# Start-up phase of the block kernel: filler transposes on the tensor engine, the arrival signal of the first modulation weights, and the order of the first operand work on the scalar engine

A Trainium2 kernel in raw Bass, reviewed for correctness before it was run.

## The reference

~~~python
import jax, jax.numpy as jnp
from jax import lax
import numpy as np
D_MODEL = 2048
BATCH = 1
SEQ = 512
DEPTH = 1
CHUNK = 64
Q_BLOCK = 128
D_MIX = D_MODEL
FOX_WIDTH = D_MIX // 2
GLA_WIDTH = D_MIX - FOX_WIDTH
FOX_HEAD_DIM = 128
FOX_HEADS = FOX_WIDTH // FOX_HEAD_DIM
GLA_HEADS = 4
GLA_DV = GLA_WIDTH // GLA_HEADS
GLA_DK = GLA_DV // 2
GLA_KEY_WIDTH = GLA_HEADS * GLA_DK
GLA_GATE_RANK = 16
GLA_GATE_TEMP = 16.0
D_FF = 4 * D_MODEL
N_MOD = 6
EPS = 1e-6
IN_SIZES = (FOX_WIDTH, FOX_WIDTH, FOX_WIDTH, FOX_HEADS,
            GLA_KEY_WIDTH, GLA_KEY_WIDTH, GLA_WIDTH, GLA_GATE_RANK, GLA_WIDTH)
IN_OFFSETS = tuple(int(o) for o in np.cumsum(IN_SIZES)[:-1])
D_IN_PROJ = int(sum(IN_SIZES))
kernel_name = "hymba_fox_gla_sandwich_adaln_block"
def rmsnorm(x, g):
    xf = x.astype(jnp.float32)
    y = xf * lax.rsqrt(jnp.mean(xf * xf, axis=-1, keepdims=True) + EPS)
    return (y * g.astype(jnp.float32)).astype(x.dtype)
def head_rmsnorm(x, g):
    xf = x.astype(jnp.float32)
    y = xf * lax.rsqrt(jnp.mean(xf * xf, axis=-1, keepdims=True) + EPS)
    return (y * g.astype(jnp.float32)).astype(x.dtype)
def forgetting_attention(q, k, v, log_f):
    s = q.shape[1]
    scale = FOX_HEAD_DIM ** -0.5
    cum = jnp.transpose(jnp.cumsum(log_f, axis=1), (0, 2, 1))
    neg = jnp.finfo(jnp.float32).min
    outs = []
    for i in range(s // Q_BLOCK):
        q0, q1 = i * Q_BLOCK, (i + 1) * Q_BLOCK
        qb, kb, vb = q[:, q0:q1], k[:, :q1], v[:, :q1]
        logits = jnp.einsum('bqhd,bkhd->bhqk', qb, kb,
                            preferred_element_type=jnp.float32) * scale
        bias = cum[:, :, q0:q1, None] - cum[:, :, None, :q1]
        q_pos = jnp.arange(q0, q1)[:, None]
        k_pos = jnp.arange(q1)[None, :]
        logits = jnp.where(q_pos >= k_pos, logits + bias, neg)
        p = jax.nn.softmax(logits, axis=-1)
        outs.append(jnp.einsum('bhqk,bkhd->bqhd', p.astype(vb.dtype), vb))
    return jnp.concatenate(outs, axis=1)
def gla_chunk_causal(q, k, v, log_a):
    b, s, h, dk = q.shape
    dv = v.shape[-1]
    nc = s // CHUNK
    qc = q.reshape(b, nc, CHUNK, h, dk).astype(jnp.float32) * (dk ** -0.5)
    kc = k.reshape(b, nc, CHUNK, h, dk).astype(jnp.float32)
    vc = v.reshape(b, nc, CHUNK, h, dv).astype(jnp.float32)
    la = log_a.reshape(b, nc, CHUNK, h, dk)
    cum = jnp.cumsum(la, axis=2)
    total = cum[:, :, -1]
    k_dec = kc * jnp.exp(total[:, :, None] - cum)
    u = jnp.einsum('bnchk,bnchv->nbhkv', k_dec, vc)
    decay = jnp.transpose(jnp.exp(total), (1, 0, 2, 3))
    def step(state, inp):
        d_n, u_n = inp
        state = d_n[..., None] * state + u_n
        return state, state
    init = jnp.zeros((b, h, dk, dv), jnp.float32)
    _, states = lax.scan(step, init, (decay, u))
    o = jnp.einsum('bnchk,nbhkv->bnchv', qc, states)
    return o.reshape(b, s, h, dv).astype(v.dtype)
def token_mixer(h, w_in, b_fgate, w_gla_a2, b_gla_a2, g_fox_out, g_gla_out, w_out):
    b, s, _ = h.shape
    proj = h @ w_in
    fq, fk, fv, ff, gq, gk, gv, ga, gr = jnp.split(proj, IN_OFFSETS, axis=-1)
    log_f = jax.nn.log_sigmoid((ff + b_fgate).astype(jnp.float32))
    fox = forgetting_attention(fq.reshape(b, s, FOX_HEADS, FOX_HEAD_DIM),
                               fk.reshape(b, s, FOX_HEADS, FOX_HEAD_DIM),
                               fv.reshape(b, s, FOX_HEADS, FOX_HEAD_DIM), log_f)
    fox = head_rmsnorm(fox, g_fox_out).reshape(b, s, FOX_WIDTH)
    log_a = jax.nn.log_sigmoid((ga @ w_gla_a2 + b_gla_a2).astype(jnp.float32)) / GLA_GATE_TEMP
    gla = gla_chunk_causal(gq.reshape(b, s, GLA_HEADS, GLA_DK),
                           gk.reshape(b, s, GLA_HEADS, GLA_DK),
                           gv.reshape(b, s, GLA_HEADS, GLA_DV),
                           log_a.reshape(b, s, GLA_HEADS, GLA_DK))
    gla = head_rmsnorm(gla, g_gla_out).reshape(b, s, GLA_WIDTH) * jax.nn.silu(gr)
    return jnp.concatenate([fox, gla], axis=-1) @ w_out
def squared_relu_mlp(h, w_mlp_in, w_mlp_out):
    return jnp.square(jax.nn.relu(h @ w_mlp_in)) @ w_mlp_out
def setup_inputs(seed: int = 0) -> dict:
    key = jax.random.key(seed)
    ks = jax.random.split(key, 20)
    nrm = lambda k, shape, s: jax.random.normal(k, shape, jnp.float32) * s
    gain = lambda k, shape: 1.0 + nrm(k, shape, 0.02)
    L = DEPTH
    return {
        "x": nrm(ks[0], (BATCH, SEQ, D_MODEL), 1.0),
        "c": nrm(ks[1], (BATCH, D_MODEL), 1.0),
        "w_ada": nrm(ks[2], (L, D_MODEL, N_MOD * D_MODEL), 0.5 * D_MODEL ** -0.5),
        "b_ada": nrm(ks[3], (L, N_MOD * D_MODEL), 0.02),
        "g_pre_mix": gain(ks[4], (L, D_MODEL)),
        "g_post_mix": gain(ks[5], (L, D_MODEL)),
        "w_in": nrm(ks[6], (L, D_MODEL, D_IN_PROJ), D_MODEL ** -0.5),
        "b_fgate": 2.0 + nrm(ks[7], (L, FOX_HEADS), 0.1),
        "w_gla_a2": nrm(ks[8], (L, GLA_GATE_RANK, GLA_KEY_WIDTH), GLA_GATE_RANK ** -0.5),
        "b_gla_a2": nrm(ks[9], (L, GLA_KEY_WIDTH), 0.02),
        "g_fox_out": gain(ks[10], (L, FOX_HEADS, FOX_HEAD_DIM)),
        "g_gla_out": gain(ks[11], (L, GLA_HEADS, GLA_DV)),
        "w_out": nrm(ks[12], (L, D_MIX, D_MODEL), D_MIX ** -0.5),
        "g_pre_mlp": gain(ks[13], (L, D_MODEL)),
        "g_post_mlp": gain(ks[14], (L, D_MODEL)),
        "w_mlp_in": nrm(ks[15], (L, D_MODEL, D_FF), D_MODEL ** -0.5),
        "w_mlp_out": nrm(ks[16], (L, D_FF, D_MODEL), D_FF ** -0.5),
    }
def reference(x, c, w_ada, b_ada, g_pre_mix, g_post_mix, w_in, b_fgate, w_gla_a2,
              b_gla_a2, g_fox_out, g_gla_out, w_out, g_pre_mlp, g_post_mlp,
              w_mlp_in, w_mlp_out):
    c_act = jax.nn.silu(c)
    for i in range(DEPTH):
        mod = (c_act @ w_ada[i] + b_ada[i])[:, None, :]
        shift_m, scale_m, gate_m, shift_f, scale_f, gate_f = jnp.split(mod, N_MOD, axis=-1)
        h = rmsnorm(x, g_pre_mix[i]) * (1.0 + scale_m) + shift_m
        y = token_mixer(h, w_in[i], b_fgate[i], w_gla_a2[i], b_gla_a2[i],
                        g_fox_out[i], g_gla_out[i], w_out[i])
        x = x + gate_m * rmsnorm(y, g_post_mix[i])
        h = rmsnorm(x, g_pre_mlp[i]) * (1.0 + scale_f) + shift_f
        y = squared_relu_mlp(h, w_mlp_in[i], w_mlp_out[i])
        x = x + gate_f * rmsnorm(y, g_post_mlp[i])
    return x
_drawn_inputs = setup_inputs
def setup_inputs(seed=0):
    import zlib
    import numpy as np
    out = dict(_drawn_inputs(seed))
    spreads = {}
    factors = {'g_pre_mix': 6.624,
     'g_post_mix': 21.421,
     'b_fgate': 6.149,
     'b_gla_a2': 8.0,
     'g_fox_out': 200.0,
     'g_gla_out': 70.855,
     'g_pre_mlp': 84.828,
     'g_post_mlp': 106.097}
    for name, (base, spread) in spreads.items():
        noise = np.random.default_rng([zlib.crc32(name.encode()), seed]).standard_normal(out[name].shape)
        drawn = base * np.exp(spread * noise) if base else spread * noise
        out[name] = __import__('jax').numpy.asarray(drawn.astype(out[name].dtype))
    for name, factor in factors.items():
        out[name] = (out[name] * factor).astype(out[name].dtype)
    return out
~~~

## The kernel before

This version passed the check below.

Parts that the change does not touch are left out, as marked.

~~~python
from contextlib import ExitStack
import numpy as np
import concourse.bass as bass
from concourse import mybir
F32 = mybir.dt.float32
F32R = mybir.dt.float32r
ALU = mybir.AluOpType
ACT = mybir.ActivationFunctionType
AX_X = mybir.AxisListType.X
P = 128
KIB = 1024
def build_block(nc, x, c, w_ada, b_ada, g_pre_mix, g_post_mix, w_in, b_fgate, w_gla_a2, b_gla_a2,
                g_fox_out, g_gla_out, w_out, g_pre_mlp, g_post_mlp, w_mlp_in, w_mlp_out, out):
    _, SEQ, D = x.shape
    KT = D // P
    TB = SEQ // P
    FOX_HEADS, FOX_DIM = g_fox_out.shape[1:]
    GLA_HEADS, GLA_DV = g_gla_out.shape[1:]
    RANK, GLA_KEYS = w_gla_a2.shape[1:]
    GLA_DK = GLA_KEYS // GLA_HEADS
    FOX_WIDTH = FOX_HEADS * FOX_DIM
    GLA_WIDTH = GLA_HEADS * GLA_DV
    D_FF = w_mlp_in.shape[2]
    CHUNK = 64
    NCH = SEQ // CHUNK
    EPS = 1e-6
    GATE_TEMP = 16.0
    MASKED = float(np.finfo(np.float32).min)
    assert FOX_DIM == P and GLA_DK == P and GLA_DV == 2 * P and SEQ == 512 and KT == 16
    FF_COL = 3 * FOX_WIDTH
    GQ_COL = FF_COL + FOX_HEADS
    GK_COL = GQ_COL + GLA_KEYS
    GV_COL = GK_COL + GLA_KEYS
    GA_COL = GV_COL + GLA_WIDTH
    GR_COL = GA_COL + RANK
    TILES = 6
    FOX_GROUPS = FOX_HEADS // 2
    GROUPS = FOX_GROUPS + GLA_HEADS
    QA, QB, KA, KB, VA, VB = range(6)
    GK, GV0, GV1, GR0, GR1, GQ = range(6)
    GLA_TILES = TILES - 1
    MM_G = KT // 2
    MM_O = KT // 4
    CG = D // 512
    FBLK = 512
    FBS = D_FF // FBLK
    HALF = SEQ // 2
    M_OUT = GROUPS * MM_G
    M_MLP = M_OUT + CG * MM_O
    M_END = M_MLP + FBS * MM_O
    GROUP_DMAS = 4
    RAW_OUT = 16 * GROUP_DMAS * (GROUPS * MM_G // 2)
    RAW_MLP = RAW_OUT + 16 * (CG * MM_O // 2)
    SHIFT_M, SCALE_M, GATE_M, SHIFT_F, SCALE_F, GATE_F = [n * D for n in range(6)]
    Q_GF = 1
    S_BLOCKS = KT // 4
    M_BLOCKS = 2 * S_BLOCKS
    F_ITEMS, G_ITEMS = KT // 2, KT // 4
    AM_BLOCK = 17
    F_USED = AM_BLOCK * M_BLOCKS
    G_USED = F_USED + FOX_GROUPS * F_ITEMS
    F_IN = 32 * M_BLOCKS
    G_IN = F_IN + 32 * FOX_GROUPS * F_ITEMS // 2
    F_COL = M_BLOCKS
    G_COL = F_COL + FOX_GROUPS
# ... lines 66 to 72 left out
    with ExitStack() as ctx:
        base = 16512
        R_A = base
        R_B = R_A + 64 * KIB
        R_C = R_B + 32 * KIB
        R_G = R_C + 48 * KIB
        R_T = R_G + 12 * KIB
        R_AD = R_G + 32 * KIB
        R_GG = R_AD + 16 * KIB
        R_K = R_GG + 8 * KIB
# ... lines 83 to 92 left out
        HID_AT = (R_B, R_G)
# ... lines 94 to 110 left out
        FILL_AT = (R_C + 16 * KIB, R_C + 32 * KIB, R_C + 24 * KIB, R_C + 40 * KIB)
# ... lines 112 to 178 left out
        GATE_ROWS = (0, 32, 64)
# ... lines 180 to 196 left out
        pair = [ctx.enter_context(nc.psum_tensor(f"pair{b}", [P, 2, 512], F32)) for b in range(4)]
        bank = [pair[b // 2][:, b % 2, :] for b in range(8)]
        BA, BB = bank[6], bank[7]
        cum_dram = nc.dram_tensor("cum_scratch", (FOX_HEADS, SEQ), F32, kind="Internal").ap()
        x1_dram = nc.dram_tensor("x1_scratch", (SEQ, D), F32, kind="Internal").ap()
        x1_t = x1_dram.rearrange("(t p) d -> p t d", p=P)
        hid_dram = nc.dram_tensor("hid_scratch", (FBS - 2, P, 14, 2 * HALF), F32, kind="Internal").ap()
        def sem(name):
            return ctx.enter_context(nc.semaphore(name))
# ... lines 206 to 237 left out
        C_TR, C_EXP, C_ACT = 1, 2, 3
        rows_steps = sem("rows_steps")
        ROWS_TR, COLS_READY = 1, 2
# ... lines 241 to 249 left out
        FZ_ABS, FZ_LN, CUM_READY, CUMQ_TR, CUMQ_READY = 1, 2, 3, 4, 5
# ... lines 251 to 339 left out
        LAST = FBS - 1
        X, W, Y, Q = range(4)
        UNITS = FBS
        unit_at = [(q, dc, q) for q in range(UNITS // 2 - 2) for dc in range(2)]
        unit_at += [(6, 0, 6), (7, 0, 7), (7, 1, 7), (6, 1, 8)]
        PAIR_OF = [0, 1, 2, 3, 4, 5, 6, 7, 6]
        SETS = len(PAIR_OF)
        U_DC0 = UNITS - 3
        P1, P3, P2, P6, P7, P5, P4 = range(7)
        HID_SLOT = (0, 6, 2, 4, 5, 3, 1)
# ... lines 350 to 359 left out
        ROLE_OF_T = (B12, B22, B11, B21)
# ... lines 361 to 383 left out
            return t[:, 0:14, :].rearrange("p (l s) n -> p l s n", l=2)[:, :, q, :]
        def blocks_of(q):
            return (FBS - 2, FBS - 1) if q == 0 else (2 * q - 2, 2 * q - 1)
        def psum_of(u, p):
            if p == P2 and u == 0:
                return Q
            return {P1: X, P2: X, P3: W, P6: Y, P5: Y, P7: Q, P4: Q}[p]
        diag = v_sum[:, 0, 0:P]
        def out_psum(cg):
            return pair[(X, W)[cg // 2]][:, cg % 2, :]
        def quarters(dc):
            return y_t1[:, :, dc, :], y_t1[:, :, 2 + dc, :], y_t2[:, :, dc, :], y_t2[:, :, 2 + dc, :]
        PIECES = [(slice(h * HALF, (h + 1) * HALF), k) for h in range(2) for k in range(KT // 2)]
        PIECES += [(slice(0, SEQ), k) for k in range(KT // 2, KT)]
        N_PIECES, SECOND, N_SECOND = len(PIECES), KT // 2, KT
        def items_used(n):
            return AM_BLOCK * (n // 4) + 4 * (n % 4)
        SPLIT_UNITS = (1, 3, 5, 7)
        def gates_read(block):
            return 3 * block + 1
        def fill_read(u):
            return gates_read(u // 2) + 1 + u % 2 if u < MM_G - 1 else FILL_TILE + GLA_HEADS - 1
        FILL_TILE = gates_read(S_BLOCKS - 1) + 2
        gg_hi_done, GG_HI = fill_halves, 3 * len(SPLIT_UNITS) + 1
        gg_lo_done, GG_LO = fill_w_lo, len(SPLIT_UNITS) + 1
        ada_split, ADA_SPLIT = fill_x_lo, 2 * len(SPLIT_UNITS) + GLA_HEADS
        a2_split, A2_SPLIT = fill_x_lo, 2 * len(SPLIT_UNITS) + 1
        def halves_of(i, part):
            return 3 * i + part + 1
        def tile_count(r, b):
            return r * (TILES - 1) + b + 1
        def gla_tile_count(r, b):
            return r * (GLA_TILES - 1) + (FOX_GROUPS + b + 1)
        def group_view(t):
            return t[:, 0:2 * TILES * P].rearrange("p (k n) -> p k n", k=2)
        def gla_view(t):
            return group_view(t)[:, :, 0:GLA_TILES * P]
        def whole_view(t):
            return t[:, :]
# ... lines 423 to 426 left out
        def _(sp):
# ... lines 428 to 493 left out
            def load_f(f, i):
                sp.wait_ge(am_used, f * F_ITEMS + (F_USED + i - 1))
                for part, col in enumerate((SCALE_F, SHIFT_F)):
                    sp.dma_start(af_item[i % 2][:, :, part, :],
                                 w_ada_t[:, 2 * i:2 * i + 2, bass.ds(f * 512 + col, 512)]).then_inc(am_in[i % 2], 16)
            def load_g(h, i):
                sp.wait_ge(am_used, h * G_ITEMS + (G_USED + i - 1))
                for part in range(2):
                    k = 4 * i + 2 * part
                    sp.dma_start(ag_item[i % 2][:, 2 * part:2 * part + 2, :],
                                 w_ada_t[:, k:k + 2, bass.ds(h * 512 + GATE_M, 512)]).then_inc(am_in[i % 2], 16)
            def load_g_rows(h, dst):
                for n, (row, col) in enumerate(((b_ada, GATE_M), (g_post_mix, 0))):
# ... lines 507 to 510 left out
                    sp.dma_start(a2h[row:row + RANK, :], w_gla_a2[0, :, cols]).then_inc(a2_in, 16)
            def load_gate(q, k, col, g_post):
                load_ada(q, k * 2 * P + col, k * 2 * P + col + P)
                sp.wait_ge(ada_col, q)
                sp.dma_start(bg_bc[:, 0, :], b_ada[0:1, bass.ds(k * 2 * P + col, 2 * P)].to_broadcast([P, 2 * P]))\
                    .then_inc(bg_in, 16)
                sp.dma_start(bg_bc[:, 1, :], g_post[0:1, bass.ds(k * 2 * P, 2 * P)].to_broadcast([P, 2 * P]))\
                    .then_inc(bg_in, 16)
            def load_am(n):
                if n >= 4:
                    sp.wait_ge(am_used, items_used(n - 3))
                block, i = divmod(n, 4)
                col = (SCALE_M, SHIFT_M)[block // S_BLOCKS] + block % S_BLOCKS * 512
                for half in range(2):
                    k = 4 * i + 2 * half
                    sp.dma_start(am_item[n % 4][:, 2 * half:2 * half + 2, :], w_ada_t[:, k:k + 2, col:col + 512])\
                        .then_inc(am_in[n % 4], 16)
            def load_x(t):
                sp.dma_start(x_raw[:, t, :], x_t[:, t, :]).then_inc(x_in[t], 16)
            def load_wm(block):
                if block == 0:
                    sp.wait_ge(wm_zero, 2)
                k = slice(4 * block, 4 * block + 4)
                sp.dma_start(wm_raw[:, k, 0:RANK], w_in_t[:, k, GA_COL:GA_COL + RANK]).then_inc(fill_in[block], 16)
                sp.dma_start(wm_raw[:, k, 32:32 + FOX_HEADS], w_in_t[:, k, FF_COL:FF_COL + FOX_HEADS])\
                    .then_inc(fill_in[block], 16)
            sp.dma_start(rows_c[:, :], c[0:1, :].rearrange("o (k p) -> (o k) p", p=P)).then_inc(c_in, 16)
            for t in range(TB):
                load_x(t)
            for block in range(S_BLOCKS):
                for n in range(4 * block, 4 * block + 4):
                    load_am(n)
# ... lines 543 to 547 left out
            FOX_AFTER = {17: (1,), 23: (2,), 25: (3,), 28: (4,), 30: (5, 6), 31: (7,)}
# ... lines 549 to 557 left out
            F_AT = {0: (0,), 1: (1,), 2: (2, 3), 4: (4,), 5: (5,), 6: (6,), 7: (7,)}
            G_AT = {0: 0, 1: 1, 4: 2, 5: 3}
# ... lines 560 to 628 left out
            for u in range(UNITS):
                n = 7 * u
                group = unit_at[u][2]
                first = u == 0 or unit_at[u - 1][2] != group
                last = u < UNITS - 1 and unit_at[u + 1][2] != group
                def next_operand(i):
# ... lines 635 to 659 left out
                    next_operand(P7)
                    next_operand(P5)
            def store_row(t):
                s = raw_at[UNITS][ROLE_OF_T[t]]
                sp.dma_start(out_t[:, t, :], v_raw[s][:, :, :].rearrange("p h n -> p (h n)")).then_inc(out_done, 16)
            sp.wait_ge(o_ready, 1)
            store_row(2)
            sp.wait_ge(o_row, CG)
            store_row(3)
            sp.wait_ge(o_ready, 2)
            store_row(0)
            for half in range(2):
                sp.wait_ge(o_ready, 3 + half)
                sp.dma_start(out_t[:, 1, half * D // 2:(half + 1) * D // 2], v_raw[raw_at[UNITS][ROLE_OF_T[1]]][:, half, :])\
                    .then_inc(out_done, 16)
            sp.wait_ge(out_done, 16 * (TB + 1))
        @block.tensor
        def _(pe):
            def split_mm(dst, a, b, start, stop, onto=False):
                pe.matmul(dst, a[0], b[0], start=start, stop=False, skip_group_check=onto)
                pe.matmul(dst, a[0], b[1], start=False, stop=False, skip_group_check=onto)
                return pe.matmul(dst, a[1], b[0], start=False, stop=stop, skip_group_check=onto)
            def group_steps(r, first, slot, tiles):
                for k in range(KT):
                    s, m = (k // 2) % 2, r * MM_G + k // 2
                    hi, lo = group_view(w_hi[s])[:, k % 2, :], group_view(w_lo[s])[:, k % 2, :]
                    if k % 2 == 0:
                        pe.wait_ge(hi_done, m + 1)
                        pe.wait_ge(lo_done, m + 1)
                    if first:
                        slot(2 * k)
# ... lines 691 to 707 left out
            def query_columns():
                pe.wait_ge(gq_used, KT)
                for h in range(GLA_HEADS):
                    pe.matmul(BA[:, 8 + h:9 + h], gq_acc[:, h * P:h * P + P], ones[:, 0:1], start=True, stop=True)
            def f_columns(f):
                pe.wait_ge(am_used, f * F_ITEMS + (F_USED + F_ITEMS))
                for part in range(2):
                    for j in range(4):
                        last = pe.matmul(BA[:, 4 * part + j:4 * part + j + 1], af_acc[:, part, j * P:j * P + P],
                                         ones[:, 0:1], start=True, stop=True)
                last.then_inc(am_sum, 1)
# ... lines 719 to 723 left out
            def ada_rows(q, dst):
                pe.wait_ge(ada_split, q + ADA_SPLIT)
                pe.matmul(dst[:, 0:2 * P], ones[:, :].bitcast(F32R), acc_hi[:, :], start=True, stop=False)
                pe.matmul(dst[:, 0:2 * P], ones[:, :].bitcast(F32R), acc_lo[:, :], start=False, stop=True).then_inc(ada_sum, 1)
            def fox_value(f, half):
                if half == 0:
                    pe.wait_ge(ev_act, 3 * f + 3)
                    pe.wait_ge(ev_dve, 3 * f + 3)
                else:
                    pe.wait_ge(am_col, f + F_COL)
                for t in range(TB):
                    last = pe.transpose((BB, BA)[half][:, t * P:t * P + P], grp[:, VA + half, t * P:t * P + P], ident[:, :])
                last.then_inc(fox_v_tr, 1)
            def fox_logit(f, j):
# ... lines 738 to 742 left out
                q_tile, k_tile = (QA, KA) if j < TB else (QB, KB)
                pe.matmul(BA[:, 0:(i + 1) * P], grp[:, q_tile, i * P:i * P + P], grp[:, k_tile, 0:(i + 1) * P],
                          start=True, stop=True).then_inc(fox_qk, 1)
            def fox_slot(s, f):
# ... lines 747 to 750 left out
                if s % 3 == 2 and 5 <= s <= 26:
# ... lines 752 to 757 left out
                    for t in range(j % TB + 1):
                        last = pe.transpose(BB[:, t * P:t * P + P], prob[:, t * P:t * P + P], ident[:, :])
                    last.then_inc(fox_p_tr, 1)
                if s % 3 == 1 and 7 <= s <= 28:
# ... lines 762 to 773 left out
            def fox_out_transpose(f, j):
                pe.wait_ge(fox_norm, 8 * f + j + 1)
                return pe.transpose(BB[:, P:2 * P], f_o[:, :], ident[:, :])
            def gla_slot(s, h, last_head=False):
                if s == 0:
# ... lines 779 to 783 left out
                    pe.wait_ge(am_col, h + G_COL)
                    pe.matmul(BA[:, :], a2_r[:, :], ga_r[:, :], start=True, stop=True).then_inc(gla_z, 1)
                if s in (1, 3):
                    if s == 3:
                        pe.wait_ge(gla_v_tok, 2 * h + 1)
                    for t in range(TB):
                        last = pe.transpose(BB[:, t * P:t * P + P], grp[:, GV0 + s // 2, t * P:t * P + P], ident[:, :])
                    last.then_inc(gla_v_tr, 1)
                if s == 8:
                    pe.wait_ge(gla_kd, h + 1)
                    for t in range(TB):
                        last = pe.transpose(BA[:, t * P:t * P + P], g_e[:, t * P:t * P + P], ident[:, :])
                    last.then_inc(gla_k_tr, 1)
                if s in (10, 13):
# ... lines 798 to 801 left out
                    for n in range(4):
                        t, rows = (n + 4 * (s == 13)) // 2, slice(CHUNK * (n % 2), CHUNK * (n % 2) + CHUNK)
                        last = pe.matmul((BA, BB)[n % 2][:, (n // 2) * GLA_DV:(n // 2 + 1) * GLA_DV],
                                         kd_tok[rows, t, :], gv_tok[rows, t, :], start=True, stop=True)
                    last.then_inc(gla_u, 1)
                if s in (16, 17):
                    if s == 16:
                        pe.wait_ge(gla_state, 2 * h + 2)
                    for n in range(4):
                        ch = n + 4 * (s == 17)
                        rows = slice(CHUNK * (n % 2), CHUNK * (n % 2) + CHUNK)
                        last = pe.matmul((BA, BB)[s - 16][rows, (n // 2) * GLA_DV:(n // 2 + 1) * GLA_DV],
                                         grp[:, GQ, ch * CHUNK:ch * CHUNK + CHUNK], states[:, ch, :],
                                         start=True, stop=True)
                    last.then_inc(gla_o, 1)
                if s in (23, 24):
                    if s == 23:
                        pe.wait_ge(gla_norm, h + 1)
                    half = s - 23
                    for t in range(TB):
                        last = pe.transpose((BA, BB)[half][:, t * P:t * P + P],
                                            g_o[:, t, half * P:half * P + P], ident[:, :])
                    last.then_inc(gla_o_tr, 1)
                if s == 28 and not last_head:
                    pe.wait_ge(gla_cat, 2 * h + 1)
                    g_rows(h, BA, gg_hi)
            pe.wait_ge(consts, 1)
            pe.wait_ge(c_in, 16)
            pe.transpose(BB[:, 0:KT], rows_c[:, :], ident[0:KT, 0:KT]).then_inc(c_steps, 1)
            pe.wait_ge(rows_in, 16 * 9)
            pe.transpose(bank[5][:, 0:6 * KT], rows_a[:, :], ident[0:6 * KT, 0:6 * KT])
            pe.transpose(bank[5][:, 128:148], rows_b[:, :], ident[0:20, 0:20]).then_inc(rows_steps, 1)
            for k in range(KT):
                if k == 0:
                    pe.wait_ge(xn_ready, TB)
                    pe.wait_ge(rows_steps, COLS_READY)
                if k >= TILES:
                    pe.wait_ge(xt_act, k - TILES + 1)
                for t in range(TB):
                    last = pe.transpose(bank[k % TILES][:, t * P:t * P + P], x_raw[:, t, k * P:k * P + P], ident[:, :])
                last.then_inc(x_tr, 1)
            def sum_columns(block):
                pe.wait_ge(am_used, items_used(4 * block + 4))
                if block:
                    pe.wait_ge(am_col, block)
                for j in range(4):
                    col = block // S_BLOCKS * 4 + j
                    last = pe.matmul(BA[:, col:col + 1], am_acc[block % 3][:, j * P:j * P + P], ones[:, 0:1],
                                     start=True, stop=True)
                last.then_inc(am_sum, 1)
            sum_columns(0)
            pe.wait_ge(xt_act, KT)
            FILL_SUMS = {3: 1, 7: 2, 11: 3, 14: S_BLOCKS}
            def fill_unit(u):
                split = u in SPLIT_UNITS
                if split:
                    i = SPLIT_UNITS.index(u)
                    pe.wait_ge(fill_w_lo, i + 1)
                for k in (2 * u, 2 * u + 1):
                    if k in FILL_SUMS:
                        sum_columns(FILL_SUMS[k])
                    if split:
                        pe.wait_ge(fill_x_lo, 2 * i + k % 2 + 1)
                    for h in range(GLA_HEADS):
                        if split:
                            last = split_mm(bank[h][:, :], (fill_hi[i % 2][:, k % 2, h, :], fill_lo[u][:, k % 2, h, :]),
                                            (in_hi[:, k, :], in_lo[:, k, :]), k == 0, k == KT - 1)
# ... lines 869 to 883 left out
            FOX_SUMS = {6: S_BLOCKS + 1, 14: S_BLOCKS + 2, 22: S_BLOCKS + 3}
            def start_slot(s):
                if s in FOX_SUMS:
                    sum_columns(FOX_SUMS[s])
                if s == 28:
                    pe.wait_ge(g_ready, 1)
                    pe.matmul(BA[0:40, 8:9], g_sum[:, :], ones[:, 0:1], start=True, stop=True).then_inc(misc_sum, 1)
            group_steps(0, True, start_slot, TILES)
            def fox_slots(f, gates=False):
# ... lines 893 to 901 left out
            def first_fox_slot(s):
                if s == 0:
                    pe.wait_ge(fz_steps, CUM_READY)
                    for t in range(TB):
                        last = pe.transpose(BA[:, t * FOX_HEADS:(t + 1) * FOX_HEADS],
                                            f_z[32:40, t * P:t * P + P], ident[32:40, 32:40])
                    last.then_inc(fz_steps, 1)
                if s == 1:
# ... lines 910 to 918 left out
            def x1_transpose(n):
# ... lines 920 to 928 left out
                for t in range(cols.start // P, cols.stop // P):
                    last = pe.transpose(bank[4 + n % 4][:, t * P:t * P + P], y[:, t, k * P:k * P + P], ident[:, :])
                last.then_inc(x_tr, 1)
            TRANSPOSES_AT = {0: (2,), 1: (3,), 2: (4, 5), 3: (6,), 4: (7,), 6: (8,), 7: (9, 10)}
# ... lines 933 to 1022 left out
            for i, (n, h) in enumerate(halves):
# ... lines 1024 to 1032 left out
                if u and first and h == 0:
                    done, count = hid_arrived(o)
                    pe.wait_ge(done, count)
                if h == 0:
                    if u == 0:
# ... lines 1038 to 1074 left out
        def _(act):
# ... lines 1076 to 1087 left out
            def evict_gla(r):
                for b in range(0, GLA_TILES, 2):
# ... lines 1090 to 1093 left out
                    act.activation(grp[:, b, :], bank[b][:, :], ACT.Copy).then_inc(ev_act, 1)
            def ada_times_c(q, half):
                if half == 0:
                    act.wait_ge(ada_in[0], 16 * (q - Q_GF + 1))
# ... lines 1098 to 1110 left out
            def fox_slot(s, f):
                if s == 1:
# ... lines 1113 to 1115 left out
                    act.wait_ge(fox_v_tr, 2 * f + 2)
                    act.activation(fv_tok[:, 1, :, :], BA[:, :].rearrange("p (t d) -> p t d", t=TB), ACT.Copy)\
                        .then_inc(fox_v_tok, 1)
                if s == 2:
# ... lines 1120 to 1144 left out
            def gla_slot(s, h):
# ... lines 1146 to 1148 left out
                if s in (2, 4):
                    half = s // 2 - 1
                    act.wait_ge(gla_v_tr, 2 * h + s // 2)
                    act.activation(gv_tok[:, :, half * P:half * P + P],
                                   BB[:, :].rearrange("p (t d) -> p t d", t=TB), ACT.Copy).then_inc(gla_v_tok, 1)
                if s == 2:
# ... lines 1155 to 1162 left out
                if s == 9:
                    act.wait_ge(gla_k_tr, h + 1)
                    act.activation(kd_tok[:, :, :], BA[:, :].rearrange("p (t d) -> p t d", t=TB), ACT.Copy)\
                        .then_inc(gla_k_tok, 1)
                if s in (17, 18):
                    n = s - 17
                    act.wait_ge(gla_o, 2 * h + n + 1)
                    act.activation(g_o[:, 2 * n:2 * n + 2, :],
                                   (BA, BB)[n][:, :].rearrange("p (t d) -> p t d", t=2), ACT.Copy,
                                   scale=GLA_DK ** -0.5).then_inc(gla_o_tok, 1)
            def gate_hi(h):
# ... lines 1174 to 1214 left out
                act.activation(in_hi[:, k, :], in_tmp[:, k, :], ACT.Copy).then_inc(mod_hi, 1)
            def park(h):
                act.wait_ge(fill_used, FILL_TILE + h)
                act.activation(gg[:, h * 512:h * 512 + 512], bank[h][:, :], ACT.Copy).then_inc(fill_park, 1)
            def fill_w_hi(u):
                i = SPLIT_UNITS.index(u)
                act.wait_ge(fill_in[u // 2], 64)
                if i > 1:
                    act.wait_ge(fill_used, fill_read(SPLIT_UNITS[i - 2]))
                act.activation(fill_hi[i % 2][:, :, :, :], fill_w[u][:, :, :, :], ACT.Copy).then_inc(fill_halves, 1)
            def fill_x_hi(k):
                act.wait_ge(fill_tmp, k + 1)
                act.activation(in_hi[:, k, :], in_tmp[:, k, :], ACT.Copy).then_inc(fill_halves, 1)
            for block in range(S_BLOCKS):
                units = [u for u in SPLIT_UNITS if u // 2 == block]
                fill_w_hi(units[0])
                for k in range(4 * block, 4 * block + 4):
                    fill_operand(k)
                for u in units:
                    if u != units[0]:
                        fill_w_hi(u)
                    fill_x_hi(2 * u)
                    fill_x_hi(2 * u + 1)
            first_hi(0)
            first_hi(1)
            modulate(0)
            park(0)
            modulate(1)
            for h in range(1, GLA_HEADS):
                park(h)
            for k in range(2, KT):
                modulate(k)
                if k % 2 and k < KT - 1:
                    split_hi((k + 1) // 2, arrived_group(0, (k + 1) // 2), (k + 1) // 2 % 2, group_view)
            split_hi(MM_G, arrived_group(1, 0), 0, group_view)
# ... lines 1250 to 1256 left out
            act.wait_ge(fz_steps, CUMQ_TR)
            act.activation(cumq[:, :, :], BA[:, 0:TB * FOX_HEADS].rearrange("p (t h) -> p t h", t=TB), ACT.Copy)\
                .then_inc(fz_steps, 1)
            act.wait_ge(fz_steps, CUMQ_READY)
# ... lines 1261 to 1268 left out
            CAT_AT = {4 * (k // 2 + 1) + 2 + k % 2: k for k in range(12)}
# ... lines 1270 to 1315 left out
            def split_hi_out(m):
                split_hi(M_OUT + m, RAW_OUT + 16 * (m // 2 + 1), m % 2)
            def square_x1(t, ready, half=None):
                cols = slice(0, D) if half is None else slice(half * D // 2, (half + 1) * D // 2)
                act.wait_ge(x1_ready, ready)
                act.activation(y[:, t, cols], x_res[:, t, cols], ACT.Square,
                               accum_out=ss_x[:, t + (half or 0):t + 1 + (half or 0)]).then_inc(x1_ss, 1)
            for cg in range(CG):
                if cg:
# ... lines 1325 to 1412 left out
            def raw_ready(u, p, h):
                if p in (P1, P3, P2):
                    done, count = raw_arrived(u, {P1: B11, P3: B22, P2: B21}[p])
                    act.wait_ge(done, count)
                elif p == P5:
                    act.wait_ge(t_dve, 2 * u + 1)
# ... lines 1419 to 1426 left out
            def start_y(u):
# ... lines 1428 to 1432 left out
                last.then_inc(y_init, 1)
            def first_copy(p, quarter, done):
                act.wait_ge(v_used, product_end(p))
                act.activation(quarters(0)[quarter], pair[psum_of(0, p)][:, :, :], ACT.Copy).then_inc(done, 1)
            FIRST_COPY = {6: (P1, 0, ev_x), 7: (P3, 1, ev_w), 11: (P6, 2, ev_y), 13: (P7, 3, ev_q)}
            def square_out(k):
                t, cg, done, count = SQUARES[k]
                act.wait_ge(done, count)
                if k >= 4:
                    act.wait_ge(o_sq, k - 3)
# ... lines 1443 to 1448 left out
            SQUARES = []
# ... lines 1450 to 1485 left out
        def _(dve):
# ... lines 1487 to 1541 left out
            def f_item(f, i, kk):
                dve.drain()
                if kk == 0:
                    dve.wait_ge(am_in[i % 2], f * (32 * F_ITEMS // 2) + (F_IN + 32 * (i // 2 + 1)))
                k = 2 * i + kk
                item, c_k = af_item[i % 2][:, kk, :, :], c_act[:, k:k + 1]
# ... lines 1548 to 1553 left out
            def gq_step(f, j):
# ... lines 1555 to 1557 left out
                dve.scalar_tensor_tensor(gq_acc[:, :], gq_item[:, j, :], mod_b[:, bass.ds(f * 4 + j, 1)], gq_acc[:, :],
                                         ALU.mult, ALU.add).then_inc(gq_used, 1)
            def g_item(h, i, half):
                dve.drain()
                if half == 0:
                    dve.wait_ge(am_in[i % 2], h * (32 * G_ITEMS // 2) + (G_IN + 32 * (i // 2 + 1)))
                total = gg[:, bass.ds(h * 512, 512)]
                for kk in (2 * half, 2 * half + 1):
# ... lines 1566 to 1592 left out
            F_AT = {s: divmod(n, 2) for n, s in enumerate((0, 1, 2, 4, 5, 8, 10, 11, 13, 14, 16, 17, 20, 22, 23, 26))}
            G_AT = {s: divmod(n, 2) for n, s in enumerate((2, 5, 9, 11, 15, 17, 19, 23))}
            GQ_AT = {7: 0, 15: 1, 19: 2, 25: 3}
# ... lines 1596 to 1644 left out
            SIG_AT, SIG_MUL = (14, 21), 22
            def gla_slot(s, h, rows=None):
                if s == 0:
                    dve.drain()
                    dve.wait_ge(gla_z, h + 1)
                    dve.tensor_scalar(g_z[:, :], BA[:, :], cols_b[:, bass.ds(h + B_A2, 1)], None, ALU.add)
                    dve.drain()
                    dve.scalar_tensor_tensor(g_e[:, :], g_z[:, :], -1.0, g_z[:, :], ALU.mult, ALU.min).then_inc(gla_abs, 1)
# ... lines 1653 to 1674 left out
                if s in (10, 13):
                    n0 = 4 * (s == 13)
                    dve.wait_ge(gla_u, 2 * h + 1 + (s == 13))
                    for n in range(n0, n0 + 4):
                        u = (BA, BB)[n % 2][:, (n - n0) // 2 * GLA_DV:((n - n0) // 2 + 1) * GLA_DV]
                        if n == 0:
                            last = dve.tensor_copy(states[:, 0, :], u)
# ... lines 1682 to 1701 left out
                if s in (24, 25):
                    half = s - 24
                    dve.drain()
                    dve.wait_ge(gla_o_tr, 2 * h + half + 1)
                    row = cat[:, bass.ds(h * 2 + (FOX_HEADS + half), 1), :].rearrange("p o n -> p (o n)")
                    dve.scalar_tensor_tensor(row, (BA, BB)[half][:, :], cols_b[:, bass.ds(h * 2 + (B_GGLA + half), 1)],
                                             sig[:, half, :], ALU.mult, ALU.mult).then_inc(gla_cat, 1)
                if rows and s in G_AT:
                    g_item(h, *G_AT[s])
                if rows and s == 26:
                    split_a2(h + 1)
                if rows and s == 26:
                    dve.wait_ge(gg_hi_done, h + GG_HI)
                    gate_lo(h, gg_hi)
                if rows and s == 29:
                    g_rows(h, BA, rows)
            dve.wait_ge(c_steps, C_EXP)
            dve.tensor_scalar(c_act[:, :], c_act[:, :], 1.0, None, ALU.add)
            dve.drain()
            dve.reciprocal(c_act[:, :], c_act[:, :])
            dve.drain()
            dve.tensor_tensor(c_act[:, :], c_act[:, :], BB[:, 0:KT], ALU.mult).then_inc(c_steps, 1)
            dve.drain()
            def add_am(n):
                block, i = divmod(n, 4)
                total = am_acc[block % 3]
                dve.wait_ge(am_in[n % 4], 32 * (n // 4 + 1))
                if i == 0 and block >= 3:
                    dve.wait_ge(am_sum, block - 2)
                for j in range(4):
                    part = (total, am_odd)[j % 2][:, :]
                    item, c_k = am_item[n % 4][:, j, :], c_act[:, 4 * i + j:4 * i + j + 1]
                    if i or j > 1 or (j and block):
                        dve.wait_ge(am_used, items_used(n) + j - 1)
                    if i or j > 1:
                        dve.scalar_tensor_tensor(part, item, c_k, part, ALU.mult, ALU.add).then_inc(am_used, 1)
                    else:
                        dve.tensor_scalar(part, item, c_k, None, ALU.mult).then_inc(am_used, 1)
                if i == 3:
                    dve.wait_ge(am_used, items_used(n) + 4)
                    dve.tensor_tensor(total[:, :], total[:, :], am_odd[:, :], ALU.add).then_inc(am_used, 1)
            def scale_x(t):
                dve.wait_ge(x_rstd, t + 1)
                dve.tensor_scalar(x_raw[:, t, :], x_raw[:, t, :], rstd[:, t:t + 1], None, ALU.mult).then_inc(xn_ready, 1)
            scale_x(0)
            dve.wait_ge(rows_steps, ROWS_TR)
            dve.tensor_copy(cols_a[:, :], bank[5][:, 0:6 * KT])
# ... lines 1749 to 1775 left out
            def mod_columns(block):
# ... lines 1777 to 1781 left out
                if block < S_BLOCKS:
                    dve.tensor_tensor(mod_a[:, k], BA[:, 0:4], col(C_SCM), ALU.add)
                    dve.drain()
                    dve.tensor_tensor(mod_a[:, k], mod_a[:, k], col(C_GPRE), ALU.mult).then_inc(am_col, 1)
                else:
                    dve.tensor_tensor(mod_b[:, k], BA[:, 4:8], col(C_SHM), ALU.add).then_inc(am_col, 1)
            def add_items(first, end):
                for n in range(first, end):
# ... lines 1790 to 1877 left out
            CAT_AT = {4 * (k // 2 + 1) + 2 + k % 2: k for k in range(12)}
            LAST_LO = 22
# ... lines 1880 to 1956 left out
            ALL, LEFT, RIGHT = slice(0, D), slice(0, D // 2), slice(D // 2, D)
# ... lines 1958 to 2047 left out
            def b12_sums(u, third):
                q = raw_at[u]
                if third:
                    done, count = raw_arrived(u, B22)
                    dve.wait_ge(done, count)
                    dve.wait_ge(t_dve, 2 * u + 1)
                    dve.tensor_tensor(v_raw[q[B12]][:, :, :], v_raw[q[B22]][:, :, :], v_raw[q[B12]][:, :, :],
                                      ALU.subtract).then_inc(t_dve, 1)
                else:
                    done, count = raw_arrived(u, B12)
                    dve.wait_ge(done, count)
                    dve.wait_ge(v_lo, product_end(7 * u + P1))
                    dve.tensor_tensor(v_raw[q[B11]][:, :, :], v_raw[q[B11]][:, :, :], v_raw[q[B12]][:, :, :],
                                      ALU.subtract).then_inc(t_dve, 1)
            def seam_b12(h, third=False):
# ... lines 2063 to 2066 left out
                if h == 0:
                    done, count = raw_arrived(0, B12)
                    dve.wait_ge(done, count)
                    dve.wait_ge(v_lo, product_end(P1))
                return dve.tensor_tensor(b11, b11, b12, ALU.subtract)
            def seam_sum(h):
                q = raw_at[0]
                done, count = raw_arrived(0, B22)
                dve.wait_ge(done, count)
                dve.drain()
                dve.tensor_tensor(v_sum[:, h, :], v_raw[q[B22]][:, h, :], v_raw[q[B11]][:, h, :], ALU.add)\
# ... lines 2078 to 2178 left out
            dve.wait_ge(o_rstd, 1)
            dve.tensor_scalar(diag, ident[:, :], rstd[:, 3:4], None, ALU.mult).then_inc(o_diag, 1)
            out_row(2, 1)
            add_product(7 * UNITS - 1)
# ... lines 2183 to 2191 left out
        def _(pool):
# ... lines 2193 to 2257 left out
            def b22_sums(u):
# ... lines 2259 to 2261 left out
                done, count = raw_arrived(u, B22)
                pool.wait_ge(done, count)
                pool.wait_ge(v_lo, product_end(7 * (u - 1) + P6))
                for h in range(2):
# ... lines 2266 to 2294 left out
_INS = ["x", "c", "w_ada", "b_ada", "g_pre_mix", "g_post_mix", "w_in", "b_fgate", "w_gla_a2", "b_gla_a2",
        "g_fox_out", "g_gla_out", "w_out", "g_pre_mlp", "g_post_mlp", "w_mlp_in", "w_mlp_out"]
def kernel(**inputs):
# ... lines 2298 to 2301 left out
    for name in _INS:
        a = np.ascontiguousarray(inputs[name])
        arrays[f"in_{name}"] = a
        args.append(nc.dram_tensor(f"in_{name}", a.shape, mybir.dt.from_np(a.dtype), kind="ExternalInput").ap())
    shape = inputs["x"].shape
    args.append(nc.dram_tensor("out", shape, F32, kind="ExternalOutput").ap())
# ... lines 2308 to 2311 left out
~~~

## The change

The change shortens the start of the kernel. Filler identity transposes keep the tensor engine busy while it waits for the normalised x, for the first modulation sums and for the first fill operands. The second half of modulation item 3 signals on its own semaphore, so VectorE can start on the first half as soon as that half lands; the output semaphore is borrowed for this and its final count raised. In block 0 ScalarE builds the four fill operands before it rounds the split weights, so they no longer wait for the weight load.

~~~diff
--- before.py
+++ after.py
@@ -395,16 +395,18 @@
             return y_t1[:, :, dc, :], y_t1[:, :, 2 + dc, :], y_t2[:, :, dc, :], y_t2[:, :, 2 + dc, :]
         PIECES = [(slice(h * HALF, (h + 1) * HALF), k) for h in range(2) for k in range(KT // 2)]
         PIECES += [(slice(0, SEQ), k) for k in range(KT // 2, KT)]
         N_PIECES, SECOND, N_SECOND = len(PIECES), KT // 2, KT
+        WARM_X, WARM_SUM, WARM_FILL = 38, 10, 13
         def items_used(n):
             return AM_BLOCK * (n // 4) + 4 * (n % 4)
         SPLIT_UNITS = (1, 3, 5, 7)
         def gates_read(block):
             return 3 * block + 1
         def fill_read(u):
             return gates_read(u // 2) + 1 + u % 2 if u < MM_G - 1 else FILL_TILE + GLA_HEADS - 1
         FILL_TILE = gates_read(S_BLOCKS - 1) + 2
+        am_tail, OUT_DONE = out_done, 16 + 16 * (TB + 1)
         gg_hi_done, GG_HI = fill_halves, 3 * len(SPLIT_UNITS) + 1
         gg_lo_done, GG_LO = fill_w_lo, len(SPLIT_UNITS) + 1
         ada_split, ADA_SPLIT = fill_x_lo, 2 * len(SPLIT_UNITS) + GLA_HEADS
         a2_split, A2_SPLIT = fill_x_lo, 2 * len(SPLIT_UNITS) + 1
@@ -522,10 +524,11 @@
                 block, i = divmod(n, 4)
                 col = (SCALE_M, SHIFT_M)[block // S_BLOCKS] + block % S_BLOCKS * 512
                 for half in range(2):
                     k = 4 * i + 2 * half
+                    done = am_tail if n == 3 and half else am_in[n % 4]
                     sp.dma_start(am_item[n % 4][:, 2 * half:2 * half + 2, :], w_ada_t[:, k:k + 2, col:col + 512])\
-                        .then_inc(am_in[n % 4], 16)
+                        .then_inc(done, 16)
             def load_x(t):
                 sp.dma_start(x_raw[:, t, :], x_t[:, t, :]).then_inc(x_in[t], 16)
             def load_wm(block):
                 if block == 0:
@@ -671,9 +674,9 @@
             for half in range(2):
                 sp.wait_ge(o_ready, 3 + half)
                 sp.dma_start(out_t[:, 1, half * D // 2:(half + 1) * D // 2], v_raw[raw_at[UNITS][ROLE_OF_T[1]]][:, half, :])\
                     .then_inc(out_done, 16)
-            sp.wait_ge(out_done, 16 * (TB + 1))
+            sp.wait_ge(out_done, OUT_DONE)
         @block.tensor
         def _(pe):
             def split_mm(dst, a, b, start, stop, onto=False):
                 pe.matmul(dst, a[0], b[0], start=start, stop=False, skip_group_check=onto)
@@ -830,8 +833,12 @@
             pe.transpose(BB[:, 0:KT], rows_c[:, :], ident[0:KT, 0:KT]).then_inc(c_steps, 1)
             pe.wait_ge(rows_in, 16 * 9)
             pe.transpose(bank[5][:, 0:6 * KT], rows_a[:, :], ident[0:6 * KT, 0:6 * KT])
             pe.transpose(bank[5][:, 128:148], rows_b[:, :], ident[0:20, 0:20]).then_inc(rows_steps, 1)
+            def keep_clock(n):
+                for _ in range(n):
+                    pe.transpose(BA[:, P:2 * P], ident[:, :], ident[:, :])
+            keep_clock(WARM_X)
             for k in range(KT):
                 if k == 0:
                     pe.wait_ge(xn_ready, TB)
                     pe.wait_ge(rows_steps, COLS_READY)
@@ -848,9 +855,11 @@
                     col = block // S_BLOCKS * 4 + j
                     last = pe.matmul(BA[:, col:col + 1], am_acc[block % 3][:, j * P:j * P + P], ones[:, 0:1],
                                      start=True, stop=True)
                 last.then_inc(am_sum, 1)
+            keep_clock(WARM_SUM)
             sum_columns(0)
+            keep_clock(WARM_FILL)
             pe.wait_ge(xt_act, KT)
             FILL_SUMS = {3: 1, 7: 2, 11: 3, 14: S_BLOCKS}
             def fill_unit(u):
                 split = u in SPLIT_UNITS
@@ -1226,13 +1235,14 @@
                 act.wait_ge(fill_tmp, k + 1)
                 act.activation(in_hi[:, k, :], in_tmp[:, k, :], ACT.Copy).then_inc(fill_halves, 1)
             for block in range(S_BLOCKS):
                 units = [u for u in SPLIT_UNITS if u // 2 == block]
-                fill_w_hi(units[0])
+                if block:
+                    fill_w_hi(units[0])
                 for k in range(4 * block, 4 * block + 4):
                     fill_operand(k)
                 for u in units:
-                    if u != units[0]:
+                    if block == 0 or u != units[0]:
                         fill_w_hi(u)
                     fill_x_hi(2 * u)
                     fill_x_hi(2 * u + 1)
             first_hi(0)
@@ -1724,13 +1734,15 @@
             dve.drain()
             def add_am(n):
                 block, i = divmod(n, 4)
                 total = am_acc[block % 3]
-                dve.wait_ge(am_in[n % 4], 32 * (n // 4 + 1))
+                dve.wait_ge(am_in[n % 4], 32 * (n // 4 + 1) - (16 if n % 4 == 3 else 0))
                 if i == 0 and block >= 3:
                     dve.wait_ge(am_sum, block - 2)
                 for j in range(4):
                     part = (total, am_odd)[j % 2][:, :]
+                    if n == 3 and j == 2:
+                        dve.wait_ge(am_tail, 16)
                     item, c_k = am_item[n % 4][:, j, :], c_act[:, 4 * i + j:4 * i + j + 1]
                     if i or j > 1 or (j and block):
                         dve.wait_ge(am_used, items_used(n) + j - 1)
                     if i or j > 1:
~~~

## The check

The check is the build for the chip, then a run in the instruction-level simulator with its race detector on. The run must end, and the outputs must be finite and agree with the reference within bounds. The ways it can end:

A. it passes
B. a data race: two accesses to the same memory (SBUF, PSUM or DRAM) that nothing orders, a PSUM bank conflict among them
C. a semaphore race: a wait that different increments can meet, or an increment or clear that is not ordered with a wait and can change what the wait sees
D. deadlock or hang: instructions wait on each other for ever, whether the build finds the cycle, the simulator stops, or the run times out
E. NaN or inf turns up in an output or on the way
F. wrong values: finite, but they differ from the reference by more than the check allows
G. a read of memory that was never written or still holds another tile's data, or an access out of bounds
H. the build refuses the kernel: no space, an operand or instruction that the hardware rules do not allow, or a check of the builder such as low-precision accumulation
I. the chip stops the program with an error

## The review, before the run

**PSUM bank BA (bank 6), least trust.** `keep_clock` issues `pe.transpose(BA[:, P:2 * P], ident[:, :], ident[:, :])` at three places.

- `WARM_X` (38) runs while ScalarE and VectorE may read BB and `bank[5]`. Nothing shown reads BA then, so it looks safe.
- `WARM_SUM` (10) precedes `sum_columns(0)`. Nothing in BA has a reader yet, so it is safe.
- `WARM_FILL` (13) follows `sum_columns(0)`, whose last matmul does `last.then_inc(am_sum, 1)`. That increment releases `mod_columns(0)`, which reads `BA[:, 0:4]` in `dve.tensor_tensor(mod_a[:, k], BA[:, 0:4], col(C_SCM), ALU.add)`.

After the last of these, the tensor engine goes straight on to 13 transposes into columns 128–255 of the same 2 KiB bank, on all 128 partitions. Its next wait on `am_col`, which VectorE raises after that read, is `pe.wait_ge(am_col, block)` in `sum_columns(1)`, reached only at k = 3 of the fill. `pe.wait_ge(xt_act, KT)` comes after the fillers and concerns ScalarE.

The bytes are disjoint, but the bank and quadrants are shared and nothing orders the two. The Trainium skill's PSUM page says that a TensorE write and a VectorE read in one bank and quadrant collide even at disjoint columns. The read starts just after `am_sum`, while the filler burst is running. Elsewhere the visible code either waits for the reader before writing that bank again or alternates BA and BB. BB, last read for `c_act`, looks free here.

**Fillers otherwise.** `ident` is ready (`pe.wait_ge(consts, 1)`). No accumulation group is open in BA, since the sums use `start=True, stop=True`. Columns 0–3 are not overwritten. Repeated overwrites come from one in-order engine.

**am_in[3] and am_tail.**
- Item 3 now gives 16 to `am_in[3]` and 16 to `out_done`. VectorE waits for 32·1 − 16 = 16, and for `am_tail` ≥ 16 before j = 2, the first slice of the second half. Correct.
- Item 7 waits for 48 = 16 + 32. Item 31 waits for 240 = 16 + 7·32. Correct.
- `load_am(7)` waits for `am_used` ≥ `items_used(4)` = 17, which follows both VectorE waits, so no later increment can meet them early and the buffer is not overwritten in flight.
- `f_item` and `g_item` use only `am_in[0]` and `am_in[1]`, whose counts are unchanged.

**out_done.** Three row stores, two half stores and the tail give 6·16 = 96, and `OUT_DONE` = 16 + 16·5 = 96. The stores wait for `o_ready` or `o_row`, far behind the VectorE wait for 16. No semaphore race is seen.

**ScalarE order in block 0.** `SPLIT_UNITS` puts only unit 1 in block 0. `fill_halves` still counts w_hi(1), x_hi(2), x_hi(3), so `halves_of` holds. `fill_x_hi` already came after the four operands, so the split matmuls gain no new cycle.

Two points rest on lines not shown. The first low part must not be computed on VectorE ahead of `mod_columns(0)`, or ScalarE and VectorE would wait on each other. The tensor engine must wait for `fill_in[0]` itself before the gate columns and unsplit unit 0, because `fill_tmp` no longer implies that ScalarE saw `fill_in[0]` ≥ 64. Both are likely but not closed.

**Numerics, shapes, space.** The order of accumulation is unchanged and no new SBUF, PSUM or semaphore is allocated. Transposing fp32 `ident` into fp32 PSUM matches existing calls.

The doubt that no visible line closes is `WARM_FILL` against the VectorE read of BA.

Chances: A 0.41, B 0.47, C 0.02, D 0.05, E 0.01, F 0.01, G 0.01, H 0.01, I 0.01.

Forecast: B

## The result

The version failed with a data race.

~~~text
PsumBankConflict: PSUM bank conflict (core 0): DVE READ(pair3) and the earlier PE WRITE(pair3) both use PSUM bank 6, partitions 0-31, and nothing orders them: the earlier instruction is PE instruction #132 and engine DVE is only synchronized with PE instructions through #119. Two engines may not access one 2048-byte PSUM bank within the same 32-partition quadrant at the same time, reads included and whether or not their bytes overlap (here partitions 0-127 on PE and 0-127 on DVE): the bank is one single-ported RAM per partition and the hardware does not arbitrate. On trn2 the NEFF runs to completion and NRT reports TRAINIUM_NC_ERROR_TYPE_PSUM_COLLISION (NRT_EXEC_COMPLETED_WITH_ERR, code 1004), a colliding read can return corrupted data and a colliding Activation or DVE write is mostly dropped; measured for every pairing of a PE write, an Activation read or write and a DVE read or write in one block, clean across quadrants and across banks. Order the two with a semaphore wait, or put them on different banks. (neuron-cc's scheduler fences such pairs, in a pass concourse does not run; Tile serializes the accesses to each PSUM bank.)
Prior Instruction I-2012 :  PE Matmult out=[dt.float32@pair3_set+128:[[1024, 128], [1, 128]]] in=[dt.float32@ident_158_set:[[128, 128], [1, 128]], dt.float32@ident_158_set:[[128, 128], [1, 128]]] start_tensor_calc=True stop_tensor_calc=True is_transpose=True tile_size=(128, 128) tile_position=(0, 0) 
Current Instruction I-14494 : DVE TensorTensor wait:S[am_sum]>=1 out=[dt.float32@mod_a_166_set:[[16, 128], [1, 4]]] in=[dt.float32@pair3_set:[[1024, 128], [1, 4]], dt.float32@cols_a_164_set+32:[[96, 128], [1, 4]]] op=AluOpType.add 
~~~

## The repair

A later version passed the same check. Against the failing version:

~~~diff
--- before.py
+++ after.py
@@ -828,43 +828,43 @@
                 if s == 28 and not last_head:
                     pe.wait_ge(gla_cat, 2 * h + 1)
                     g_rows(h, BA, gg_hi)
             pe.wait_ge(consts, 1)
             pe.wait_ge(c_in, 16)
             pe.transpose(BB[:, 0:KT], rows_c[:, :], ident[0:KT, 0:KT]).then_inc(c_steps, 1)
             pe.wait_ge(rows_in, 16 * 9)
             pe.transpose(bank[5][:, 0:6 * KT], rows_a[:, :], ident[0:6 * KT, 0:6 * KT])
             pe.transpose(bank[5][:, 128:148], rows_b[:, :], ident[0:20, 0:20]).then_inc(rows_steps, 1)
-            def keep_clock(n):
+            def keep_clock(n, unread):
                 for _ in range(n):
-                    pe.transpose(BA[:, P:2 * P], ident[:, :], ident[:, :])
-            keep_clock(WARM_X)
+                    pe.transpose(unread[:, 0:P], ident[:, :], ident[:, :])
+            keep_clock(WARM_X, BA)
             for k in range(KT):
                 if k == 0:
                     pe.wait_ge(xn_ready, TB)
                     pe.wait_ge(rows_steps, COLS_READY)
                 if k >= TILES:
                     pe.wait_ge(xt_act, k - TILES + 1)
                 for t in range(TB):
                     last = pe.transpose(bank[k % TILES][:, t * P:t * P + P], x_raw[:, t, k * P:k * P + P], ident[:, :])
                 last.then_inc(x_tr, 1)
             def sum_columns(block):
                 pe.wait_ge(am_used, items_used(4 * block + 4))
                 if block:
                     pe.wait_ge(am_col, block)
                 for j in range(4):
                     col = block // S_BLOCKS * 4 + j
                     last = pe.matmul(BA[:, col:col + 1], am_acc[block % 3][:, j * P:j * P + P], ones[:, 0:1],
                                      start=True, stop=True)
                 last.then_inc(am_sum, 1)
-            keep_clock(WARM_SUM)
+            keep_clock(WARM_SUM, BA)
             sum_columns(0)
-            keep_clock(WARM_FILL)
+            keep_clock(WARM_FILL, BB)
             pe.wait_ge(xt_act, KT)
             FILL_SUMS = {3: 1, 7: 2, 11: 3, 14: S_BLOCKS}
             def fill_unit(u):
                 split = u in SPLIT_UNITS
                 if split:
                     i = SPLIT_UNITS.index(u)
                     pe.wait_ge(fill_w_lo, i + 1)
                 for k in (2 * u, 2 * u + 1):
                     if k in FILL_SUMS:
~~~

## Why

**The fault.** `sum_columns(0)` ends with `last.then_inc(am_sum, 1)`, and the line after it is `keep_clock(WARM_FILL)`. That call issues 13 times `pe.transpose(BA[:, P:2 * P], ident[:, :], ident[:, :])`, with no wait before it and no increment on it.

BA is `bank[6]`, that is `pair[3][:, 0, :]`. The increment on `am_sum` releases the VectorE read `dve.tensor_tensor(mod_a[:, k], BA[:, 0:4], col(C_SCM), ALU.add)` in `mod_columns(0)`. From then on VectorE may read columns 0–3 of bank 6 while TensorE writes columns 128–255 of it, on all 128 partitions.

**The count.** The tensor engine's PSUM writes up to this point, in code order, come to:

- 3 transposes of `rows_c`, `rows_a` and `rows_b`;
- 38 for `WARM_X`, total 41;
- 16 × 4 transposes of x, total 105;
- 10 for `WARM_SUM`, total 115;
- 4 matmuls of `sum_columns(0)`, total 119;
- 13 for `WARM_FILL`, total 132.

The message gives these two numbers: VectorE is "only synchronized with PE instructions through #119", and the earlier instruction is "PE instruction #132". So the wait `S[am_sum]>=1` covers the sums, and the named write is the last filler. Its output `pair3_set+128` is `BA[:, P:2 * P]`, and its `is_transpose=True` fits. The reader writes four columns of `mod_a`, which fits block 0.

Nothing orders the other direction either. TensorE's next wait on `am_col`, which VectorE raises after that read, is `pe.wait_ge(am_col, block)` inside `sum_columns(1)`, which `FILL_SUMS` places at k = 3 of the fill, after the fillers. The wait `pe.wait_ge(xt_act, KT)` also follows the fillers.

**The repair.** `keep_clock` takes the destination as an argument, and the third call becomes `keep_clock(WARM_FILL, BB)`. BB is bank 7, so the fillers no longer touch the bank that VectorE reads.

The earlier readers of bank 7 that the printed code shows are done by then. VectorE's read of `BB[:, 0:KT]` for `c_act` precedes every `add_am` in VectorE's program. `sum_columns(0)` waits for `am_used`, which `add_am` raises. The wait for `C_EXP`, by its name the end of ScalarE's exponential step, comes before that VectorE read. The repair is a cure, because the two accesses now lie in different banks.

The first two calls stay on BA. They precede the increment on `am_sum` in the tensor engine's order, so `mod_columns(0)` is ordered after them.

The move from `P:2 * P` to `0:P` has no part in the cure. On BA the fillers now overwrite columns 0–3 before `sum_columns(0)`, whose matmuls use `start=True` and replace them. By the same reasoning `BB[:, P:2 * P]` would serve as well (not run).

The repair leaves the `am_tail` signal, the raised `OUT_DONE` and the new ScalarE order as they were, and that version passed, so they had no part in this failure.

**What is not settled.** The message shows missing order, not how far the read and the burst overlap in time. Whether the fillers gain any speed is not shown.

## On a chip

Yes, it could do harm. The Trainium skill's PSUM page says that a TensorE write and a VectorE read in one bank and quadrant collide even at disjoint columns when they overlap in time: the run ends with status 1004 and the read can return wrong data, which here would enter `mod_a` and so the modulated input. Whether the 13 fillers and the read really meet on a given run depends on timing that no run above shows.

## The review in hindsight

The forecast of B was right and named the exact place. The deciding step was to ask what the increment on `am_sum` releases and what the tensor engine does next: "the tensor engine goes straight on to 13 transposes into columns 128–255 of the same 2 KiB bank". Judging by bank and quadrant rather than by bytes did the rest. The review also noted that BB looks free, which is the bank the repair uses.

One flaw is the weight. With the missing order worked out, A still got 0.41, close to B's 0.47. The fillers carry no `then_inc`, so no VectorE wait could be aimed at them directly. On VectorE's side, only a wait, direct or through another engine, on some later tensor engine increment could have covered them. Saying so would have supported a firmer forecast.

The two points it left open, about the first low part on VectorE and `fill_in[0]` on the tensor engine, caused no failure: the repaired version keeps the same ScalarE order and passed.

## What to carry to other kernels

When filler work is added to an engine, choose its PSUM bank as carefully as that of real work: the conflict rule goes by bank and 32-partition quadrant, so unused columns of a bank in use are not free. Look at the increments before the filler, find which readers or writers on other engines they release, and check whether any that may still be running uses the filler's bank. An increment covers nothing that its engine issues after it, so writes placed after it need their own order or a bank and 32-partition quadrant that no other engine reads or writes meanwhile.
